# A change to a kernel

A Trainium2 kernel in raw Bass. Each change is traced through the code before it is run; then its result is given, and at the end why.

## The inputs

From the reference program:

~~~python
D_MODEL = 1024
BATCH = 1
SEQ = 256
DEPTH = 1
HEAD_DIM = 64
SWA_HEADS = 8
SWA_KV_HEADS = 2
SWA_WINDOW = 128
SWA_BLOCK = 128
RNN_WIDTH = D_MODEL
RNN_BLOCKS = 16
RNN_BLOCK_WIDTH = RNN_WIDTH // RNN_BLOCKS
RNN_CONV = 4
RGLRU_C = 8.0
MOBA_HEADS = 8
MOBA_BLOCK = 256
MOBA_TOPK = 3
NUM_BUCKETS = 32
MAX_DISTANCE = 2048
D_FF = 2816
FFN_CONV = 3
RMS_EPS = 1e-6
NEG_INF = -1e30
N_BRANCH = 3
SWA_Q = SWA_HEADS * HEAD_DIM
SWA_KV = SWA_KV_HEADS * HEAD_DIM
MOBA_W = MOBA_HEADS * HEAD_DIM
IN_WIDTHS = (SWA_Q, SWA_KV, SWA_KV, RNN_WIDTH, RNN_WIDTH, MOBA_W, MOBA_W, MOBA_W, N_BRANCH * D_MODEL)
IN_OFFSETS = tuple(sum(IN_WIDTHS[:i + 1]) for i in range(len(IN_WIDTHS) - 1))
D_IN = sum(IN_WIDTHS)
D_MIX = SWA_Q + RNN_WIDTH + MOBA_W
DEPTH_2 = 2
MEM_LEN = 256
CONV_D = D_MODEL
CONV_K = 31
N_HEADS = 8
V_DIM = 2 * HEAD_DIM
QK_D = N_HEADS * 2 * HEAD_DIM
ATTN_D = N_HEADS * V_DIM
Q_BLOCK = 128
N_BUCKETS = 32
MAX_DISTANCE_2 = 128
POOL_WINDOWS = (2, 4, 8, 16)
X_HEADS = 4
def setup_inputs(seed=0):
    out = dict(first_inputs(seed))
    for name, value in second_inputs(seed + 1).items():
        if name != "x":
            out[name + "_2"] = value
    return out
def setup_inputs(seed=0):
    import zlib
    import numpy as np
    out = dict(_drawn_inputs(seed))
    spreads = {}
    factors = {'norm_mix': 5.022,
     'norm_ffn': 2.702,
     'qnorm_a': 8.0,
     'knorm_a': 8.0,
     'sinks': 8.0,
     'rnn_conv_b': 7.56,
     'rnn_gate_a_b': 8.0,
     'rnn_gate_x_b': 8.0,
     'qnorm_c': 8.0,
     'knorm_c': 8.0,
     'ffn_conv_b': 6.599,
     'conv_dw_b_2': 2.894,
     'conv_ln_b_2': 6.385,
     'attn_lam_2': 5.036}
    for name, (base, spread) in spreads.items():
        noise = np.random.default_rng([zlib.crc32(name.encode()), seed]).standard_normal(out[name].shape)
        drawn = base * np.exp(spread * noise) if base else spread * noise
        out[name] = __import__('jax').numpy.asarray(drawn.astype(out[name].dtype))
    for name, factor in factors.items():
        out[name] = (out[name] * factor).astype(out[name].dtype)
    return out
~~~

## The kernel

This version passes the check below. Parts that the changes do not touch are left out, as marked.

~~~python
import math
from contextlib import ExitStack
import concourse.bass as bass
from concourse import mybir
F32 = mybir.dt.float32
F32R = mybir.dt.float32r
ALU = mybir.AluOpType
ACT = mybir.ActivationFunctionType
AX_X = mybir.AxisListType.X
P = 128
T = 256
TT = T // P
D = 1024
NF = D // P
DFF = 2816
HD = 64
LINE = 384
ROWS = P * (LINE + 1)
# ... lines 19 to 21 left out
CONV_K = 31
RNN_K = 4
FFN_K = 3
LAYERS = 2
UNIT_KT = 4
COLS = 256
# ... lines 28 to 33 stand in the diff
W_IN_1 = dict(qa=(0, 512), ka=(512, 128), va=(640, 128), xr=(768, 1024), yr=(1792, 1024), qc=(2816, 512),
              kc=(3328, 512), vc=(3840, 512), g=(4352, 3072))
W_IN_2 = dict(a=0, gt=1024, q=2048, k=3072, v=4096, pool=5120, gates=6144)
COL = {}
ROW_TILES = []
def _layout():
    def tile(parts):
        base = sum(n for n, _ in ROW_TILES)
        at = 0
# ... lines 43 to 61 left out
def plan(stop=None):
    S = []
    units = []
    readers = {}
    stat = [0]
# ... lines 67 to 70 left out
    def add(kind, **k):
        S.append((kind, k))
    def gemm(w, col, kts, x, evac, ft0=0, form="F", cols=COLS, side=(), src=None, **k):
# ... lines 74 to 77 left out
        for j in range(n):
            nk = min(per, kts - j * per)
            u = dict(k, n=len(units), w=w, col=col, kt0=j * per, nkt=nk, x=x, ft0=ft0, form=form, cols=cols,
                     pair=p["id"], first=j == 0, last=j == n - 1, src=src)
# ... lines 82 to 91 left out
    def order():
        seen, last, splits, raw = {}, None, [], []
        for kind, k in S:
            if k.get("s") is not None and k["s"] not in seen:
                seen[k["s"]] = last
                last = k["s"]
# ... lines 98 to 110 left out
    def split(buf, gen, src, fts=NF, ft0=0, **k):
# ... lines 112 to 136 left out
    def x_stats(key):
        flush_residual()
        s = new_stat()
        for p in range(4):
            add("square", key=key, src="x", p=p, v=xv[0])
        add("stat", key=key, s=s)
        add("rstd", key=key, s=s, out="RX")
# ... lines 144 to 178 left out
    def done(tag):
        return stop == tag
    def residual(key, form, **k):
        xv[0] += 1
        pending.append(dict(key=key, form=form, v=xv[0], **k))
# ... lines 184 to 201 left out
    first_mods, behind = [], []
    for n in range(3, NF):
        first, second, sums = mod_vector(n, initial, 2 * n)
        first_mods += [first, on_pe.pop(0), second] + behind
        behind = [sums]
    first_mods += on_pe + behind + [("mod_sum", dict(first=0, count=2 * NF, s=initial))]
# ... lines 208 to 213 stand in the diff
        add("bias_rows", which=i)
# ... lines 215 to 221 stand in the diff
    waiting, normed = [], []
    def qk_units(name, n, dst, gain):
        for j in range(n):
            s = new_stat()
            normed.append(s)
            b = len(normed) % 2
            k = dict(dst=dst, ft=2 * j, b=b, before=normed[-3] if len(normed) > 2 else None)
# ... lines 229 to 234 left out
            waiting.append(dict(dst=dst, ft=2 * j, gain=gain, s=s, b=b))
# ... lines 236 to 283 left out
    def mod_slots(chunks):
        slots, behind = [], []
        for n in chunks:
            s = new_stat()
            first, second, sums = mod_vector(n, s, 0)
# ... lines 289 to 302 left out
    first = len(moba) * 3 // 7
# ... lines 304 to 338 left out
        key = f"l{l}f{i}"
# ... lines 340 to 356 left out
    def z2(l, name, j, evac, form="F", **k):
        gemm("w_in_2", W_IN_2[name] + j * COLS, NF, ("H", f"l{l}m"), evac, form=form, l=l, **k)
    def mixer(l):
        key = f"l{l}m"
# ... lines 361 to 366 left out
        def keys_values():
            add("rstd_cols", key=key, s=new_stat())
            for j in range(4):
                z2(l, "k", j, "evac_scaled", dst="k", ft=2 * j, by=1.0)
            add("hankel", which=2, l=l, after=("unit", readers["HID"]))
            for j in range(4):
                z2(l, "v", j, "evac_v2", form="T", dst="v", c0=j * COLS)
            z2(l, "q", 0, "evac_scaled", dst="q", ft=0, by=HD ** -0.5)
# ... lines 375 to 381 stand in the diff
                add("window", l=l, g=g, gen=key + "p", after=after, s=new_stat())
            inputs(2)
            query(1)
            window(3)
            inputs(0)
            window(2)
            query(2)
            window(1)
# ... lines 390 to 406 left out
        last = collect(merge_attention)
# ... lines 408 to 436 left out
        key, mem = f"l{l}c", f"l{l}cm"
# ... lines 438 to 478 left out
def build(nc, a, out, scratch, marks, final, stop=None):
    steps, splits, raws, stat_before = plan(stop)
    ctx = ExitStack()
    sb = lambda name, shape, dt=F32: ctx.enter_context(nc.sbuf_tensor(name, shape, dt))
    RAWB = sb("raw_weights", [P, RAW, UNIT_KT, COLS])
    WH, WL = sb("weights_hi", [P, SPLIT, UNIT_KT, COLS], F32R), sb("weights_lo", [P, SPLIT, UNIT_KT, COLS], F32R)
    X, Y = sb("x_res", [P, NF, T]), sb("y", [P, NF, T])
    SQ = sb("squares", [P, NF, T])
    RX, RY, RQ = sb("rstd_x", [P, T]), sb("rstd_y", [P, T]), sb("rstd_q", [P, 2, T])
    RT = sb("rstd_tok", [P, TT])
    ASQ = sb("small_squares", [P, 2, 2, T])
    CT = sb("param_cols", [P, NCOLS])
    HALFB = sb("half_gate_bias", [P, 2 * NF])
    MODC = sb("mod_cols", [P, 48])
    ACC = sb("mod_partial", [P, 2, COLS])
    CC, SP4, QG = sb("silu_c", [P, NF]), sb("softplus4", [P, NF]), sb("qk_gains", [P, 4])
    ONES, IDENT, HEADS = (sb(n, [P, P]) for n in ("ones", "ident", "headsum"))
    EPS = sb("eps", [P, 4])
    LAM, SINK = sb("neg_lam", [P, LAYERS]), sb("neg_sinks", [P, 8])
    NM, DEN, RD, ES = sb("neg_max", [P, 4]), sb("den", [P, 4]), sb("rden", [P, 4]), sb("sink_exp", [P, 4])
    HH, HL = sb("h_hi", [P, NF, T], F32R), sb("h_lo", [P, NF, T], F32R)
    def overlay(**shapes):
        with ExitStack() as c:
            return {n: c.enter_context(nc.sbuf_tensor(n, *(s if isinstance(s, tuple) else (s,)), F32)
                                       if not isinstance(s, tuple) else nc.sbuf_tensor(n, s[0], s[1]))
# ... lines 504 to 519 left out
                  win=[P, 4, T + P])
    o_c = overlay(mh=([P, NF, T], R), ml=([P, NF, T], R), xq=[P, NF, T], xk=[P, NF, T], xv=[P, TT, D],
                  e3=[P, 2, 2, T], pt3=[P, 2 * 512], memt=[P, TT, D], memf=[P, NF, T],
                  msq=[P, NF, T], rm=[P, T])
    o_o = overlay(otok=[P, TT, D])
    o_b1["bt1"] = o_b1["rg"][:, 0]
    RT8 = sb("adapt_gain", [P, NF])
# ... lines 527 to 534 stand in the diff
    STAT = PB[:, 3, :]
    TURN = PB[:, 2, :]
    PV = PB[:, 2, :]
    names = [f"raw_landed{i}" for i in range(RAW)] + [
        "consts_in", "ident_in", "x_in", "bias_in", "small_in", "windows_in", "hankel_in", "line_out", "bias_rows", "mem_in", "rows_in", "blocks_in", "y_out",
        "weights_rounded", "weights_rest", "gemm_done", "act_drain", "vec_drain", "act_norm", "vec_norm", "pe_norm",
        "act_attn", "vec_attn", "pe_attn", "act_rnn", "vec_rnn", "pe_rnn", "act_ffn", "vec_ffn", "act_split",
        "vec_split", "act_conv", "vec_conv", "hidden_rest", "vec_mod", "c_in", "rows_in2", "act_gelu", "vec_gelu", "pe_mod", "act_setup", "vec_setup",
        "pe_setup", "pool_setup"]
    sems = {n: ctx.enter_context(nc.semaphore(n)) for n in names}
    count = {}
    def up(name, reached=None, by=1):
        count[name] = count.get(name, 0) + by
        if reached is not None:
            marks[reached] = (name, count[name])
        return count[name]
    def mark(reached, name):
        marks[reached] = (name, count[name])
    def at(*reached):
        assert reached in marks or not final, reached
        return marks.get(reached, (None, 1))[1]
    def done(reached):
        assert reached in marks or not final, reached
        name, value = marks.get(reached, (names[0], 1))
        return sems[name], value
# ... lines 560 to 566 left out
    BUF = {"x": X, "y": Y, "qa": o_b1["qa"], "ka": o_b1["ka"], "qc": o_b1["qc"], "kc": o_b1["kc"], "va": o_b1["va"],
           "vc": o_b1["vc"], "XC": o_b1["xc"], "q": o_m["q"], "k": o_m["k"], "v": o_m["v"], "xq": o_c["xq"],
           "xk": o_c["xk"], "xv": o_c["xv"], "memf": o_c["memf"], "pt": o_m["pu"][:].rearrange("p f t -> p (f t)").rearrange("p (b d) -> p b d", b=TT), "TMP": o_m["tmp2"],
           }
    def col(name, i=0, n=1):
        return CT[:, COL[name][0] + i:COL[name][0] + i + n]
# ... lines 573 to 579 stand in the diff
        wide = buf[:, i].rearrange("p k n -> p (k n)").rearrange("p (k n) -> p k n", n=u["cols"])
        return wide[:, 0:u["nkt"], :]
    def att(cfg, i):
        if cfg in ("swa", "moba"):
            q, k, v = (o_b1["qa"], o_b1["ka"], o_b1["va"]) if cfg == "swa" else (o_b1["qc"], o_b1["kc"], o_b1["vc"])
            kt = i // 2 if cfg == "swa" else i
            vcol = (lambda m: (i // 2) * HD) if cfg == "swa" else (lambda m: (2 * i + m) * HD)
            return dict(maps=2, q=[q[64 * m:64 * m + 64, i, :] for m in (0, 1)],
# ... lines 588 to 599 left out
        return dict(maps=1, q=[[q[:, 2 * i + f, :] for f in (0, 1)]], k=[[k[:, 2 * i + f, :] for f in (0, 1)]],
                    v=[[v[:, b, (2 * i + f) * P:(2 * i + f + 1) * P] for b in (0, 1)] for f in (0, 1)],
                    hank=None, E=o_c["e3"], PT=o_c["pt3"], o=q[:, 2 * i:2 * i + 2, :], causal=False, pack="cross",
                    hname=None)
# ... lines 604 to 610 left out
        src, f, gen = k["src"], k["f"], k["gen"]
# ... lines 612 to 630 left out
    def _(sp):
# ... lines 632 to 634 left out
        src = {"norm_mix": a["norm_mix"], "norm_ffn": a["norm_ffn"], "b_mod": a["b_mod"],
               "rnn_conv_w": a["rnn_conv_w"], "rnn_conv_b": a["rnn_conv_b"], "gate_a_b": a["rnn_gate_a_b"],
               "gate_x_b": a["rnn_gate_x_b"], "lambda": a["rnn_lambda"], "ffn_conv_w": a["ffn_conv_w"],
               "ffn_conv_b": a["ffn_conv_b"]}
# ... lines 639 to 643 left out
        def load_rows(tiles, sem, mark):
            for i in tiles:
                for name, at_, n in ROW_TILES[i][1]:
# ... lines 647 to 653 left out
                    first = used.get(name, 0)
# ... lines 655 to 658 left out
        for u in raws:
# ... lines 660 to 678 left out
            dst = RAWB[:, r % RAW, 0:u["nkt"], :] if u["src"] == "dup" else unit_of(RAWB, r % RAW, u)
            sem = f"raw_landed{r % RAW}"
            if u["src"] == "dup":
                for g in range(4):
                    c = u["col"] + (g // 2) * HD
                    sp.dma_start(dst[:, :, g * HD:(g + 1) * HD], w[:, :, c:c + HD]).then_inc(sems[sem], 16)
                    up(sem, ("landed", r), by=16)
            else:
                sp.dma_start(dst, w[:, :, u["col"]:u["col"] + u["cols"]]).then_inc(sems[sem], 16)
                up(sem, ("landed", r), by=16)
        sp.wait_ge(sems["act_setup"], at("otok"))
# ... lines 690 to 692 left out
    def _(pe):
        state = dict(att=None, scores=None)
        def stat_free(s):
            if stat_before.get(s) is not None:
                pe.wait_ge(*done(("stat_read", stat_before[s])))
        def pe_unit(u):
            xh, xl = xbuf(*u["x"])
# ... lines 700 to 710 stand in the diff
                    f = u["ft0"] + u["kt0"] + kt
# ... lines 712 to 719 stand in the diff
                        else:
                            mm = pe.matmul(ps[:, c, 0:u["cols"]], x[:, f, c * P:(c + 1) * P],
                                           unit_of(w, m, u)[:, kt, :], start=start, stop=stop_)
            mm.then_inc(sems["gemm_done"], 1)
            up("gemm_done", ("unit", u["n"]))
        def pe_window(k):
            ps, u, g = STAT.rearrange("p (a t) -> p a t", a=2), BUF["pt"], k["g"]
            stat_free(k["s"])
            pe.wait_ge(*done(("tm", "pt", k["l"], g * COLS)))
# ... lines 729 to 733 left out
            mm.then_inc(sems["pe_norm"], 1)
            up("pe_norm", ("stat", k["s"]))
        def pe_params(k):
# ... lines 737 to 739 left out
            else:
                pe.wait_ge(sems["rows_in2"], at("rows2"))
                pe.wait_ge(sems["act_setup"], at("lines_read"))
# ... lines 743 to 747 left out
        def pe_turn_x(k):
# ... lines 749 to 755 left out
        def pe_mod(u):
            if u["by"] == "vector":
                return
            pe.wait_ge(*done(("landed", u["raw"])))
            pe.wait_ge(sems["vec_setup"], at("cc"))
# ... lines 761 to 764 left out
            mm.then_inc(sems["pe_mod"], 1)
            up("pe_mod", ("free", u["raw"]))
            mark(("mod_cols", u["s"]), "pe_mod")
        def pe_mod_col(k):
            stat_free(k["s"])
            pe.wait_ge(sems["vec_mod"], at("mod_partial", k["turn"]))
            for i in range(2):
                mm = pe.matmul(STAT[:, k["at"] + i:k["at"] + i + 1], ACC[:, k["turn"] % 2, i * P:(i + 1) * P],
                               ONES[:, 0:1], start=True, stop=True)
            mm.then_inc(sems["pe_mod"], 1)
            up("pe_mod", ("mod_added", k["turn"]))
            mark(("mod_cols", k["s"]), "pe_mod")
# ... lines 777 to 782 stand in the diff
                               start=True, stop=True)
            mm.then_inc(sems["pe_setup"], 1)
            up("pe_setup", ("lines_ps",))
        def pe_stat(k):
            squares = o_c["msq"] if k["key"].endswith("cm") else SQ
            stat_free(k["s"])
            pe.wait_ge(sems["vec_setup"], at("ones"))
            for f in range(NF):
                pe.wait_ge(sems["act_norm"], at("sq", k["key"], f // 2))
# ... lines 792 to 797 stand in the diff
            pe.wait_ge(sems["act_drain"], at("sqy", k["s"], k["c"]))
            for f in (2 * k["c"], 2 * k["c"] + 1):
                mm = pe.matmul(STAT[:, 0:T], ONES[:], SQ[:, f, :], start=f == 0, stop=f == NF - 1)
            mm.then_inc(sems["pe_norm"], 1)
            up("pe_norm", ("stat", k["s"]) if k["c"] == 3 else None)
        def pe_rstd_cols(k):
            stat_free(k["s"])
            src = o_c["rm"] if k["key"].endswith("cm") else RX
            pe.wait_ge(sems["act_norm"], at("rstd", k["key"]))
            for t in range(TT):
                mm = pe.transpose(STAT[:, t * P:(t + 1) * P], src[:, t * P:(t + 1) * P], IDENT[:])
            mm.then_inc(sems["pe_norm"], 1)
            up("pe_norm", ("rt_ps", k["s"]))
        def pe_qk_norm(k):
            stat_free(k["s"])
            pe.wait_ge(sems["act_drain"], at("asq", k["dst"], k["ft"]))
            pe.wait_ge(sems["consts_in"], at("consts"))
            mm = pe.matmul(STAT[:, :], HEADS[:], ASQ[:, k["b"]].rearrange("p a t -> p (a t)"), start=True, stop=True)
            mm.then_inc(sems["pe_norm"], 1)
            up("pe_norm", ("stat", k["s"]))
        def pe_scores(k):
# ... lines 819 to 825 left out
                pe.wait_ge(sems["act_setup"], at("lines_read"))
            state["scores"] = (k["cfg"], k["i"])
            if k["cfg"] in ("swa", "moba"):
                pe.wait_ge(sems["vec_norm"], at("qk", "qa" if k["cfg"] == "swa" else "qc", k["i"] // 2 * 2))
                pe.wait_ge(sems["vec_norm"], at("qk", "ka", 0))
            elif k["cfg"][:4] == "diff":
                pe.wait_ge(sems["vec_drain"], at("fm", "q", int(k["cfg"][-1]), k["i"] // 2 * 2))
            else:
                pe.wait_ge(sems["vec_drain"], at("fm", "xq", int(k["cfg"][-1]), 2 * k["i"]))
                pe.wait_ge(sems["vec_drain"], at("fm", "xk", int(k["cfg"][-1]), 6))
            for qt in range(2):
                nk = P * (qt + 1) if c["causal"] else T
                for m in range(c["maps"]):
                    ps = scores_at(c, qt, m, nk)
# ... lines 840 to 905 left out
            mm.then_inc(sems["pe_norm"], 1)
# ... lines 907 to 912 left out
            mm.then_inc(sems["pe_norm"], 1)
            up("pe_norm", ("stat", k["s"]))
        def pe_mem_turn(k):
# ... lines 916 to 920 left out
            for half in range(2):
                if half:
                    pe.wait_ge(sems["vec_norm"], at("memf", f"l{k['l']}", 0))
# ... lines 924 to 928 left out
                mm.then_inc(sems["pe_norm"], 1)
                up("pe_norm", ("mem_ps", k["l"], half))
        def pe_finish(k):
            pe.wait_ge(sems["vec_norm"], at("x", last_x, 3))
            for p in last_pairs:
                pe.wait_ge(sems["act_drain"], at("evac", p))
            for t in range(TT):
                for f in range(NF):
# ... lines 937 to 943 stand in the diff
        for kind, k in steps:
            if kind in parts:
                parts[kind](k)
    @block.scalar
    def _(act):
        state = dict(rq=None)
        def hi(m):
# ... lines 951 to 953 left out
            act.wait_ge(*done(("landed", u["raw"])))
            if m >= SPLIT:
                act.wait_ge(sems["gemm_done"], at("unit", splits[m - SPLIT]["n"]))
            act.copy(unit_of(WH, m % SPLIT, u), unit_of(RAWB, u["raw"] % RAW, u)).then_inc(sems["weights_rounded"], 1)
            up("weights_rounded", ("rounded", m))
        def rstd(dst, src, scale, eps, sem, name, s):
            act.activation(dst, src, ACT.Ln, bias=EPS[:, eps:eps + 1], scale=scale).then_inc(sems[sem], 1)
            act.wait_ge(sems[sem], up(sem, ("stat_read", s)))
            act.activation(dst, dst, ACT.Exp, scale=-0.5).then_inc(sems[sem], 1)
            up(sem, name)
        def act_setup(k):
            act.wait_ge(sems["c_in"], at("c_in"))
            act.activation(o_set["sgc"][:], o_set["c_cols"][:], ACT.Tanh, scale=0.5).then_inc(sems["act_setup"], 1)
            act.wait_ge(sems["act_setup"], up("act_setup", ("c_tanh",)))
        def act_params(k):
# ... lines 969 to 971 left out
                act.copy(CT[:, at_:at_ + n], PBF[:, i * P:i * P + n]).then_inc(sems["act_setup"], 1)
                act.wait_ge(sems["act_setup"], up("act_setup", ("cols", k["part"])))
            if k["part"] == 0:
                act.activation(o_set["spt"][:, 0, :], col("lambda", 0, 8), ACT.Abs).then_inc(sems["act_setup"], 1)
                act.wait_ge(sems["act_setup"], up("act_setup"))
                act.activation(o_set["spt"][:, 0, :], o_set["spt"][:, 0, :], ACT.Exp, scale=-1.0).then_inc(sems["act_setup"], 1)
                act.wait_ge(sems["act_setup"], up("act_setup", ("sp_exp",)))
                act.mul(HALFB[:, 0:8], col("gate_a_b", 0, 8), 0.5).then_inc(sems["act_setup"], 1)
                act.wait_ge(sems["act_setup"], up("act_setup"))
                act.mul(HALFB[:, 8:16], col("gate_x_b", 0, 8), 0.5).then_inc(sems["act_setup"], 1)
                act.wait_ge(sems["act_setup"], up("act_setup", ("half_bias",)))
                act.wait_ge(sems["vec_setup"], at("lam_sum"))
                act.activation(o_set["lams"][:], o_set["lams"][:], ACT.Exp).then_inc(sems["act_setup"], 1)
                act.wait_ge(sems["act_setup"], up("act_setup", ("lam_exp",)))
        def act_bias(k):
            act.wait_ge(sems["pe_setup"], at("lines_ps"))
            for i in range(3):
                act.copy(o_set["lines"][:, i, :], PB[0:8, i, 0:LINE]).then_inc(sems["act_setup"], 1)
                act.wait_ge(sems["act_setup"], up("act_setup", ("lines_read",)))
        def act_log_exp(k):
            act.preload_act_table_set("natural_log_exp_and_others")
        def act_square(k):
            p = k["p"]
            of_x = k["src"] == "x"
            squares = SQ if of_x else o_c["msq"]
            act.wait_ge(*done(("x", k["v"], p) if of_x else ("memf", k["key"][:2], p // 2)))
            act.activation(squares[:, 2 * p:2 * p + 2, :], BUF[k["src"]][:, 2 * p:2 * p + 2, :],
                           ACT.Square).then_inc(sems["act_norm"], 1)
            up("act_norm", ("sq", k["key"], p))
        def act_rstd(k):
# ... lines 1002 to 1007 stand in the diff
                if k["after"] is not None:
                    act.wait_ge(sems["gemm_done"], at("unit", k["after"]))
                act.activation(HH[:, f, :], Y[:, f, :], ACT.Identity, bias=MODC[:, 8 * k["shift"] + f:8 * k["shift"] + f + 1]).then_inc(sems["act_split"], 1)
                up("act_split", ("split_hi", "H", k["key"], f))
        def act_split(k):
            h = xbuf(k["buf"], k["gen"])[0]
            f = k["f"]
            act.wait_ge(*done(ready_of(k)))
            if k["after"] is not None:
                act.wait_ge(sems["gemm_done"], at("unit", k["after"]))
            src = source(k)
            c = k.get("col")
            scale = 0.5 if k.get("half") else 1.0
            act.activation(h[:, k["ft0"] + f, :], src, ACT.Copy, scale=col(c[0], c[1] + f) if c else scale).then_inc(sems["act_split"], 1)
            up("act_split", ("split_hi", k["buf"], k["gen"], k["ft0"] + f))
        def act_evac_y(k):
            act.wait_ge(sems["gemm_done"], at("unit", k["last_unit"]))
            ft = k["ft"]
            if k["sq"] is None:
                act.copy(Y[:, ft:ft + 2, :], slot(k["id"])).then_inc(sems["act_drain"], 1)
                up("act_drain", ("evac", k["id"]))
                mark(("y", k["yk"], ft // 2), "act_drain")
                return
            act.activation(SQ[:, ft:ft + 2, :], slot(k["id"]), ACT.Square).then_inc(sems["act_drain"], 1)
            up("act_drain", ("sqy", k["sq"], ft // 2))
            for i in range(2):
                act.activation(Y[:, ft + i, :], slot(k["id"])[:, i, :], ACT.Copy,
                               scale=col(k["gain"][0], k["gain"][1] + ft + i)).then_inc(sems["act_drain"], 1)
                up("act_drain", ("evac", k["id"]))
            mark(("y", k["yk"], ft // 2), "act_drain")
        def act_evac_qk(k):
            act.wait_ge(sems["gemm_done"], at("unit", k["last_unit"]))
            b = k["b"]
            if k["before"] is not None:
                act.wait_ge(sems["pe_norm"], at("stat", k["before"]))
            act.activation(ASQ[:, b], slot(k["id"]), ACT.Square).then_inc(sems["act_drain"], 1)
            up("act_drain")
            mark(("asq", k["dst"], k["ft"]), "act_drain")
        def act_qk_norm(k):
            act.wait_ge(sems["pe_norm"], at("stat", k["s"]))
            if state["rq"] is not None:
                act.wait_ge(*done(state["rq"]))
            rstd(RQ[:].rearrange("p a t -> p (a t)"), STAT[:, :], 1.0 / HD, 0, "act_norm", ("rstd_q", k["s"]), k["s"])
# ... lines 1051 to 1057 stand in the diff
            c = att(k["cfg"], k["i"])
            act.wait_ge(sems["vec_attn"], at("max", k["cfg"], k["i"]))
            for qt in range(2):
                nk = P * (qt + 1) if c["causal"] else T
                for m in range(c["maps"]):
                    j = 2 * qt + m
                    logits = scores_at(c, qt, m, nk) if c["maps"] == 1 else c["E"][:, qt, m, 0:nk]
                    act.activation(c["E"][:, qt, m, 0:nk], logits, ACT.Exp, bias=NM[:, j:j + 1], accum_out=DEN[:, j:j + 1]).then_inc(sems["act_attn"], 1)
                    up("act_attn", ("exps", k["cfg"], k["i"]))
            if k["cfg"] == "swa":
                act.activation(ES[:], ES[:], ACT.Exp).then_inc(sems["act_attn"], 1)
                up("act_attn", ("sink_exp", k["cfg"], k["i"]))
        def act_turn(k):
# ... lines 1071 to 1073 left out
            act.copy(c["PT"][:, m * n:(m + 1) * n], TURN[:, 0:n]).then_inc(sems["act_attn"], 1)
# ... lines 1075 to 1095 left out
            act.copy(Y[:, s, :], slot(k["id"])).then_inc(sems["act_drain"], 1)
            up("act_drain")
            act.activation(SQ[:, s, :], slot(k["id"]), ACT.Square).then_inc(sems["act_drain"], 1)
# ... lines 1099 to 1104 left out
        def act_rnn_gate(k):
            f = k["f"]
            act.wait_ge(sems["pe_rnn"], at("gates", f))
            act.wait_ge(sems["act_setup"], at("half_bias"))
            if f >= 2:
                act.wait_ge(sems["vec_rnn"], at("m2", f - 2))
            for g in range(2):
                act.activation(o_b1["rg"][:, f % 2, g, :], STAT[:, g * T:(g + 1) * T], ACT.Tanh, scale=0.5,
                               bias=HALFB[:, 8 * g + f:8 * g + f + 1]).then_inc(sems["act_rnn"], 1)
# ... lines 1114 to 1123 left out
        def act_rnn_sqrt(k):
            for h in range(2):
                s = slice(4 * h, 4 * h + 4)
                act.wait_ge(sems["vec_rnn"], at("m2", 4 * h + 3))
                act.activation(o_b1["s_all"][:, s, :], o_b1["s_all"][:, s, :], ACT.Sqrt,
                               scale=0.25).then_inc(sems["act_rnn"], 1)
# ... lines 1130 to 1136 left out
            act.activation(gt, slot(k["id"]), ACT.Tanh, scale=0.5).then_inc(sems["act_drain"], 1)
# ... lines 1138 to 1143 left out
            act.wait_ge(sems["vec_drain"], at("evac", k["id"] - 1))
            act.activation(gt, gt, ACT.Tanh, scale=0.5).then_inc(sems["act_drain"], 1)
# ... lines 1146 to 1151 left out
        def act_up1(k):
# ... lines 1153 to 1159 left out
            act.copy(o_f1["up"][:, v, :, FFN_K - 1:], slot(k["id"])).then_inc(sems["act_drain"], 1)
# ... lines 1161 to 1163 left out
            for i in range(2):
                f = 22 * v + 2 * j + i
                act.activation(o_f1["uc"][:, j % 2, v, i, :], slot(k["id"])[:, i, :], ACT.Identity,
                               scale=col("ffn_conv_w", 44 * (FFN_K - 1) + f),
                               bias=col("ffn_conv_b", f)).then_inc(sems["act_drain"], 1)
# ... lines 1169 to 1183 left out
            act.wait_ge(sems["pe_norm"], at("stat", k["s"]))
# ... lines 1185 to 1190 left out
        def act_cln_var(k):
            act.wait_ge(sems["pe_norm"], at("stat", k["s"]))
            rstd(RY[:], STAT[:, 0:T], 1.0 / D, 1, "act_conv", ("cln_rstd", k["l"]), k["s"])
        def act_cln_out(k):
# ... lines 1195 to 1197 left out
            act.activation(Y[:, s, :], o_m["tmp2"][:, s, :], ACT.Tanh, scale=0.5).then_inc(sems["act_conv"], 1)
            up("act_conv", ("cln_tanh", l, p))
        def act_window(k):
            f = 2 * k["g"]
            act.wait_ge(sems["pe_norm"], at("stat", k["s"]))
            if k["after"] is not None:
                act.wait_ge(sems["gemm_done"], at("unit", k["after"]))
            act.copy(o_m["gh2"][:, f:f + 2, :], STAT.rearrange("p (a t) -> p a t", a=2)).then_inc(sems["act_split"], 1)
            up("act_split", ("split_hi", "G", k["gen"], f))
        def act_evac_pool_w(k):
            l, g = k["l"], k["g"]
            act.wait_ge(sems["gemm_done"], at("unit", k["last_unit"]))
            for i in range(2):
                f = 2 * g + i
                act.activation(o_m["gh2"][:, f, :], slot(k["id"])[:, i, :], ACT.Copy, scale=col(f"pscale{l}", f)).then_inc(sems["act_split"], 1)
                up("act_split", ("split_hi", "G", f"l{l}mq", f))
        def act_finish(k):
# ... lines 1215 to 1221 stand in the diff
                     rnn_sqrt=act_rnn_sqrt, evac_gate=act_evac_gate, evac_branch=act_gate_tanh, evac_glu=act_gate_tanh, evac_ffn_val=act_ffn_val, evac_up1=act_up1,
                     hid_split=act_hid_split, conv31=act_conv31, cln_mean=act_cln_mean, cln_var=act_cln_var,
                     cln_out=act_cln_out, window=act_window, evac_pool_w=act_evac_pool_w, finish=act_finish)
        for kind, k in steps:
            if kind == "presplit":
                hi(k["m"])
            if kind == "unit":
# ... lines 1229 to 1232 left out
    def _(dve):
        def lo(m):
# ... lines 1235 to 1238 left out
            dve.tensor_tensor(unit_of(WL, m % SPLIT, u), unit_of(RAWB, u["raw"] % RAW, u), unit_of(WH, m % SPLIT, u), ALU.subtract).then_inc(sems["weights_rest"], 1)
            up("weights_rest", ("rest", m))
            mark(("free", u["raw"]), "weights_rest")
        def vec_setup(k):
            V = "vec_setup"
            dve.wait_ge(sems["act_setup"], at("c_tanh"))
            sg = o_set["sgc"][:]
            dve.scalar_tensor_tensor(out=sg, in0=sg, scalar=1.0, in1=o_set["c_cols"][:], op0=ALU.add, op1=ALU.mult).then_inc(sems["vec_setup"], 1)
            dve.wait_ge(sems["vec_setup"], up("vec_setup"))
            dve.tensor_scalar(CC[:], sg, 0.5, None, ALU.mult).then_inc(sems["vec_setup"], 1)
            dve.wait_ge(sems["vec_setup"], up("vec_setup", ("cc",)))
            dve.memset(ONES[:], 1.0).then_inc(sems["vec_setup"], 1)
            dve.wait_ge(sems["vec_setup"], up("vec_setup", ("ones",)))
            dve.memset(EPS[:, 0:1], RMS_EPS).then_inc(sems["vec_setup"], 1)
            dve.wait_ge(sems["vec_setup"], up("vec_setup"))
            dve.memset(EPS[:, 1:2], LN_EPS).then_inc(sems["vec_setup"], 1)
            dve.wait_ge(sems["vec_setup"], up("vec_setup", ("eps",)))
            dve.memset(o_set["relb"][32:33, :], 1.0).then_inc(sems["vec_setup"], 1)
            dve.wait_ge(sems["vec_setup"], up("vec_setup", ("relb",)))
            dve.wait_ge(sems["small_in"], at("small"))
            dve.tensor_scalar(SINK[:], o_set["sinks_in"][:], -1.0, None, ALU.mult).then_inc(sems["vec_setup"], 1)
            dve.wait_ge(sems["vec_setup"], up("vec_setup"))
            lam = o_set["lamb"][:].rearrange("p (a two d) -> p a two d", two=2, d=HD)
            dve.tensor_tensor(o_set["lamp"][:], lam[:, :, 0, :], lam[:, :, 1, :], ALU.mult).then_inc(sems["vec_setup"], 1)
            dve.wait_ge(sems["vec_setup"], up("vec_setup"))
            dve.tensor_reduce(o_set["lams"][:], o_set["lamp"][:], AX_X, ALU.add).then_inc(sems["vec_setup"], 1)
            dve.wait_ge(sems["vec_setup"], up("vec_setup", ("lam_sum",)))
# ... lines 1266 to 1269 left out
                dve.tensor_copy(X[:, 2 * p:2 * p + 2, :].rearrange("p f t -> p (f t)"), GPF[:, 2 * p * T:(2 * p + 2) * T]).then_inc(sems["vec_setup"], 1)
                dve.wait_ge(sems["vec_setup"], up("vec_setup", ("x", 0, p)))
            dve.wait_ge(sems["act_setup"], at("sp_exp"))
            e, y, y2, s, t = (o_set["spt"][:, i, :] for i in range(5))
            dve.tensor_scalar(y, e, 2.0, None, ALU.add).then_inc(sems["vec_setup"], 1)
            dve.wait_ge(sems["vec_setup"], up("vec_setup"))
            dve.reciprocal(y, y).then_inc(sems["vec_setup"], 1)
            dve.wait_ge(sems["vec_setup"], up("vec_setup"))
            dve.tensor_tensor(y, y, e, ALU.mult).then_inc(sems["vec_setup"], 1)
            dve.wait_ge(sems["vec_setup"], up("vec_setup"))
            dve.tensor_tensor(y2, y, y, ALU.mult).then_inc(sems["vec_setup"], 1)
            dve.wait_ge(sems["vec_setup"], up("vec_setup"))
            dve.memset(s, 1.0 / 21).then_inc(sems["vec_setup"], 1)
            dve.wait_ge(sems["vec_setup"], up("vec_setup"))
            for n in range(19, 0, -2):
                dve.tensor_tensor(s, s, y2, ALU.mult).then_inc(sems["vec_setup"], 1)
                dve.wait_ge(sems["vec_setup"], up("vec_setup"))
                dve.tensor_scalar(s, s, 1.0 / n, None, ALU.add).then_inc(sems["vec_setup"], 1)
                dve.wait_ge(sems["vec_setup"], up("vec_setup"))
            dve.tensor_tensor(s, s, y, ALU.mult).then_inc(sems["vec_setup"], 1)
            dve.wait_ge(sems["vec_setup"], up("vec_setup"))
            dve.tensor_scalar(t, col("lambda", 0, 8), -1.0, 0.0, ALU.mult, ALU.max).then_inc(sems["vec_setup"], 1)
            dve.wait_ge(sems["vec_setup"], up("vec_setup"))
            dve.scalar_tensor_tensor(out=s, in0=s, scalar=2.0, in1=t, op0=ALU.mult, op1=ALU.add).then_inc(sems["vec_setup"], 1)
# ... lines 1294 to 1315 left out
        def vec_mod(u):
# ... lines 1317 to 1322 left out
            for kt in range(UNIT_KT):
                c = CC[:, u["kt0"] + kt:u["kt0"] + kt + 1]
                if kt == 0 and u["half"] == 0:
                    dve.tensor_scalar(acc, raw[:, kt, :], c, None, ALU.mult).then_inc(sems["vec_mod"], 1)
# ... lines 1327 to 1331 left out
        def vec_mod_sum(k):
            s = slice(k["first"], k["first"] + k["count"])
            dve.wait_ge(sems["pe_mod"], at("mod_cols", k["s"]))
            dve.wait_ge(sems["act_setup"], at("cols", 0))
            dve.tensor_tensor(MODC[:, s], STAT[:, 0:k["count"]], col("b_mod", k["first"], k["count"]), ALU.add).then_inc(sems["vec_mod"], 1)
            dve.wait_ge(sems["vec_mod"], up("vec_mod", ("stat_read", k["s"])))
        def vec_adapt(k):
            V = "vec_norm"
            a8 = RT8[:]
            dve.tensor_scalar(a8, MODC[:, 8 * k["scale"]:8 * k["scale"] + 8], 1.0, None, ALU.add).then_inc(sems["vec_norm"], 1)
            dve.wait_ge(sems["vec_norm"], up("vec_norm"))
            dve.tensor_tensor(a8, a8, col(k["norm"], 0, 8), ALU.mult).then_inc(sems["vec_norm"], 1)
            dve.wait_ge(sems["vec_norm"], up("vec_norm"))
            dve.wait_ge(sems["act_norm"], at("rstd", k["rstd"]))
            dve.wait_ge(sems["line_out"], at("lines_out"))
# ... lines 1347 to 1357 stand in the diff
            src = source(k)
            c = k.get("col")
            dve.wait_ge(sems["act_split"], at("split_hi", k["buf"], k["gen"], d))
            if c or k.get("half"):
                ins = dve.scalar_tensor_tensor(out=l_[:, d, :], in0=src, scalar=col(c[0], c[1] + f) if c else 0.5,
                                               in1=h[:, d, :], op0=ALU.mult, op1=ALU.subtract)
# ... lines 1364 to 1367 left out
        def vec_scaled_y(k):
# ... lines 1369 to 1373 left out
            dve.wait_ge(sems["act_norm"], at("rstd", k["key"] + "y"))
            dve.tensor_tensor(Y[:, s, :], Y[:, s, :], bc(RY[:]), ALU.mult).then_inc(sems["vec_norm"], 1)
# ... lines 1376 to 1391 left out
        def vec_rstd_cols(k):
            dve.wait_ge(sems["pe_norm"], at("rt_ps", k["s"]))
            dve.tensor_copy(RT[:], STAT.rearrange("p (t q) -> p t q", q=P)[:, 0:TT, 0]).then_inc(sems["vec_norm"], 1)
            dve.wait_ge(sems["vec_norm"], up("vec_norm", ("stat_read", k["s"])))
        def vec_evac_qk(k):
            dve.wait_ge(sems["act_drain"], at("asq", k["dst"], k["ft"]))
            dve.tensor_copy(BUF[k["dst"]][:, k["ft"]:k["ft"] + 2, :], slot(k["id"])).then_inc(sems["vec_drain"], 1)
            up("vec_drain", ("evac", k["id"]))
            mark(("qk_raw", k["dst"], k["ft"]), "vec_drain")
        def vec_qk_norm(k):
            d = BUF[k["dst"]][:, k["ft"]:k["ft"] + 2, :]
            dve.wait_ge(sems["act_norm"], at("rstd_q", k["s"]))
            dve.wait_ge(sems["vec_drain"], at("qk_raw", k["dst"], k["ft"]))
            dve.scalar_tensor_tensor(out=d, in0=d, scalar=QG[:, k["gain"]:k["gain"] + 1], in1=RQ[:], op0=ALU.mult, op1=ALU.mult).then_inc(sems["vec_norm"], 1)
            up("vec_norm", ("rq_read", k["s"]))
            mark(("qk", k["dst"], k["ft"]), "vec_norm")
        def vec_scaled(k):
            dve.wait_ge(sems["gemm_done"], at("unit", k["last_unit"]))
            dve.wait_ge(sems["act_norm"], at("rstd", k["x"][1]))
            dve.scalar_tensor_tensor(out=BUF[k["dst"]][:, k["ft"]:k["ft"] + 2, :], in0=slot(k["id"]), scalar=k["by"], in1=bc((o_c["rm"] if k["x"][0] == "M" else RX)[:]), op0=ALU.mult, op1=ALU.mult).then_inc(sems["vec_drain"], 1)
            up("vec_drain", ("evac", k["id"]))
            mark(("fm", k["dst"], k["l"], k["ft"]), "vec_drain")
# ... lines 1414 to 1420 stand in the diff
                mark(("tm", k["dst"], k["l"], c), "vec_drain")
        def vec_softmax(k):
            V, c = "vec_attn", att(k["cfg"], k["i"])
            M = c["maps"]
            dve.wait_ge(sems["pe_attn"], at("scores", k["cfg"], k["i"]))
            if M == 2:
# ... lines 1427 to 1536 left out
        def vec_rnn_mult(k):
            f = k["f"]
            t, sq, av = o_b1["s_all"][:, f, :], o_b1["rg"][:, f % 2, 0, :], o_b1["xr"][:, f, 0:T]
# ... lines 1540 to 1651 left out
        def vec_conv31(k):
            l = k["l"]
            pair = (k["f"], k["f"] + 1)
            added = {}
            dve.wait_ge(sems["act_conv"], at("conv0", l, k["f"] + 1))
            for j in range(1 + k["part"] * CONV_TAPS, 1 + (k["part"] + 1) * CONV_TAPS):
                for f in pair:
# ... lines 1659 to 1662 left out
                    dve.scalar_tensor_tensor(out=Y[:, f, :], in0=o_m["zp"][:, f, j:j + T], scalar=col(f"dw{l}", 8 * j + f), in1=Y[:, f, :], op0=ALU.mult, op1=ALU.add).then_inc(sems["vec_conv"], 1)
                    added[f] = up("vec_conv", ("conv_part", l, f, k["part"]))
            mark(("conv", l), "vec_conv")
        def vec_window(k):
            f = 2 * k["g"]
            dve.wait_ge(sems["act_split"], at("split_hi", "G", k["gen"], f))
            dve.tensor_tensor(o_m["gl2"][:, f:f + 2, :], STAT.rearrange("p (a t) -> p a t", a=2), o_m["gh2"][:, f:f + 2, :], ALU.subtract).then_inc(sems["vec_split"], 1)
            up("vec_split", ("split", "G", k["gen"], f))
            mark(("split", "G", k["gen"], f + 1), "vec_split")
            mark(("stat_read", k["s"]), "vec_split")
        def vec_pool_w(k):
            l, g = k["l"], k["g"]
# ... lines 1675 to 1681 stand in the diff
        def vec_cln_mean(k):
            dve.wait_ge(sems["act_conv"], at("mu", k["l"]))
            dve.wait_ge(sems["vec_conv"], at("conv", k["l"]))
            dve.tensor_tensor(Y[:], Y[:], bc(RY[:], NF), ALU.subtract).then_inc(sems["vec_conv"], 1)
            dve.wait_ge(sems["vec_conv"], up("vec_conv", ("centred", k["l"])))
        def vec_cln_out(k):
# ... lines 1688 to 1690 left out
            dve.tensor_tensor(Y[:, s, :], Y[:, s, :], bc(RY[:]), ALU.mult).then_inc(sems["vec_conv"], 1)
# ... lines 1692 to 1701 left out
        def vec_mem_turn(k):
            for half in range(2):
                dve.wait_ge(sems["pe_norm"], at("mem_ps", k["l"], half))
                dve.tensor_copy(o_c["memf"][:, 4 * half:4 * half + 4, :].rearrange("p f t -> p (f t)"), PBF[:, 0:1024]).then_inc(sems["vec_norm"], 1)
                up("vec_norm", ("memf", f"l{k['l']}", half))
        parts = dict(setup=vec_setup, params=vec_params, turn_x=vec_turn_x, mod=vec_mod, mod_sum=vec_mod_sum, adapt=vec_adapt, split=vec_split,
# ... lines 1708 to 1722 left out
    def _(pool):
# ... lines 1724 to 1739 left out
        def pool_bias_rows(k):
# ... lines 1741 to 1743 left out
            dst = bass.AP(tensor=scratch.tensor, offset=3 * 8 * LINE + i * 8 * ROWS, ap=[[ROWS, 8], [LINE + 1, P], [1, LINE]])
            pool.dma_start(dst, src).then_inc(sems["bias_rows"], 16)
            up("bias_rows", ("bias_rows",), by=16)
        def pool_hankel(k):
# ... lines 1748 to 1751 left out
            dst = o_m["hank2"] if k["which"] == 2 else o_b1["hank1"]
# ... lines 1753 to 1780 left out
        parts = dict(setup=pool_setup, bias=pool_bias, bias_rows=pool_bias_rows, hankel=pool_hankel, mem_load=pool_mem_load, hid_split=pool_hid_split, pads1=pool_blocks)
# ... lines 1782 to 1827 left out
~~~

## The check

Each version is built for the chip and then run in the instruction-level simulator with its race detector on. The run must end, and the outputs must be finite and agree with the reference within bounds. A version can fail by a data race, a semaphore race, a deadlock, NaN or inf, wrong values, a read of memory that it has not written, or a refusal by the build. The simulator fills memory that was never written with NaN and refuses most reads of bytes that still belong to an earlier tile.

## Change 1, to the kernel above

~~~diff
--- before.py
+++ after.py
@@ -28,6 +28,7 @@
 RAW = 6
 SPLIT = 4
 AHEAD = SPLIT - 1
+RING = 4
 CONV_PARTS = 10
 CONV_TAPS = (CONV_K - 1) // CONV_PARTS
 NEG = -1e30
@@ -208,6 +209,11 @@
     S += first_mods[:8]
     add("params", part=0)
     add("turn_x")
+    for p in range(4):
+        add("square", key="b1x", src="x", p=p, v=0)
+    add("x_stat")
+    add("log_exp")
+    add("x_rstd")
     S += first_mods[8:16]
     add("bias")
     for i in range(3):
@@ -215,7 +221,6 @@
     S += first_mods[16:]
     for m in range(AHEAD):
         add("presplit", m=m)
-    x_stats("b1x")
     add("adapt", key="b1h", rstd="b1x", shift=0, scale=1, norm="norm_mix", after=None, v=0)
     def z1(name, j, evac, form="F", cols=COLS, **k):
         gemm("w_in", W_IN_1[name][0] + j * COLS, NF, ("H", "b1h"), evac, form=form, cols=cols, **k)
@@ -375,7 +380,8 @@
         def queries_pool():
             after = readers.get("G")
             def inputs(j):
-                z2(l, "pool", j, "evac_v2", form="T", cols=2 * COLS, dst="pt", c0=j * COLS)
+                for c in (j, j + 1):
+                    z2(l, "pool", c, "evac_v2", form="T", dst="pt", c0=c * COLS)
             def query(j):
                 z2(l, "q", j, "evac_scaled", dst="q", ft=2 * j, by=HD ** -0.5)
             def window(g):
@@ -527,8 +533,8 @@
     MGS = {"b1": SQ[:], "m": o_m["pu"][:]}
     last_x = max([k["v"] for kind, k in steps if kind == "residual"], default=0)
     n_pairs = 1 + max([k["id"] for kind, k in steps if kind.startswith("evac")], default=-1)
-    last_pairs = [p for p in (n_pairs - 2, n_pairs - 1) if p >= 0]
-    GP = ctx.enter_context(nc.psum_tensor("gemm_ps", [P, 2, 2, 512], F32))
+    last_pairs = range(n_pairs - RING, n_pairs)
+    GP = ctx.enter_context(nc.psum_tensor("gemm_ps", [P, RING, 2, COLS], F32))
     PB = ctx.enter_context(nc.psum_tensor("misc_ps", [P, 4, 512], F32))
     GPF = GP[:].rearrange("p a b c -> p (a b c)")
     PBF = PB[:].rearrange("p a b -> p (a b)")
@@ -573,7 +579,7 @@
     def bc(ap, n=2):
         return ap.unsqueeze(1).to_broadcast([P, n, T])
     def slot(pid):
-        return GP[:, pid % 2, :, 0:T]
+        return GP[:, pid % RING]
     def unit_of(buf, i, u):
         if u["cols"] <= COLS:
             return buf[:, i, 0:u["nkt"], 0:u["cols"]]
@@ -700,11 +706,11 @@
             m = u["m"] % SPLIT
             pe.wait_ge(sems["weights_rest"], at("rest", u["m"]))
             if u["first"]:
-                if u["pair"] >= 2:
-                    pe.wait_ge(*done(("evac", u["pair"] - 2)))
+                if u["pair"] >= RING:
+                    pe.wait_ge(*done(("evac", u["pair"] - RING)))
                 else:
                     pe.wait_ge(sems["vec_setup"], at("x", 0, 3))
-            ps = GP[:, u["pair"] % 2, :, :]
+            ps = slot(u["pair"])
             tiles = u["cols"] // P if u["form"] == "F" else TT
             for kt in range(u["nkt"]):
                 for c in range(tiles):
@@ -712,8 +718,8 @@
                     if c == 0:
                         pe.wait_ge(*done(("split", *u["x"], f)))
                     for n, (w, x) in enumerate(((WH, xh), (WH, xl), (WL, xh))):
-                        start = u["first"] and kt == 0 and n == 0
-                        stop_ = u["last"] and kt == u["nkt"] - 1 and n == 2
+                        start = u["first"] and kt == 0 and n == 0 and c == 0
+                        stop_ = u["last"] and kt == u["nkt"] - 1 and n == 2 and c == tiles - 1
                         if u["form"] == "F":
                             mm = pe.matmul(ps[:, c, 0:T], w[:, m, kt, c * P:(c + 1) * P], x[:, f, :],
                                            start=start, stop=stop_)
@@ -777,6 +783,7 @@
         def pe_bias(k):
             pe.wait_ge(sems["bias_in"], at("bias_in"))
             pe.wait_ge(sems["vec_setup"], at("relb"))
+            pe.wait_ge(sems["act_norm"], at("rstd", "b1x"))
             pe.wait_ge(sems["act_setup"], at("cols", 0))
             for i in range(3):
                 mm = pe.matmul(PB[0:8, i, 0:LINE], o_set["relb"][:, 8 * i:8 * i + 8], o_set["onehot"][:, i, :],
@@ -792,6 +799,13 @@
                 mm = pe.matmul(STAT[:, 0:T], ONES[:], squares[:, f, :], start=f == 0, stop=f == NF - 1)
             mm.then_inc(sems["pe_norm"], 1)
             up("pe_norm", ("stat", k["s"]))
+        def pe_x_stat(k):
+            pe.wait_ge(sems["vec_setup"], at("ones"))
+            for f in range(NF):
+                pe.wait_ge(sems["act_norm"], at("sq", "b1x", f // 2))
+                mm = pe.matmul(TURN[:, 0:T], ONES[:], SQ[:, f, :], start=f == 0, stop=f == NF - 1)
+            mm.then_inc(sems["pe_norm"], 1)
+            up("pe_norm", ("x_stat",))
         def pe_ystat(k):
             if k["c"] == 0:
                 stat_free(k["s"])
@@ -937,7 +951,7 @@
                     mm = pe.transpose(GPF[:, t * D + f * P:t * D + (f + 1) * P], X[:, f, t * P:(t + 1) * P], IDENT[:])
             mm.then_inc(sems["pe_setup"], 1)
             up("pe_setup", ("out_ps",))
-        parts = dict(unit=pe_unit, window=pe_window, params=pe_params, turn_x=pe_turn_x, mod=pe_mod, mod_col=pe_mod_col, bias=pe_bias, stat=pe_stat, ystat=pe_ystat,
+        parts = dict(unit=pe_unit, window=pe_window, params=pe_params, turn_x=pe_turn_x, mod=pe_mod, mod_col=pe_mod_col, bias=pe_bias, stat=pe_stat, x_stat=pe_x_stat, ystat=pe_ystat,
                      rstd_cols=pe_rstd_cols, qk_norm=pe_qk_norm, scores=pe_scores, turn=pe_turn, pv=pe_pv,
                      subln=pe_subln, rnn_gate=pe_rnn_gate, cln_mean=pe_cln_mean, cln_var=pe_cln_var,
                      mem_turn=pe_mem_turn, finish=pe_finish)
@@ -1002,6 +1016,13 @@
             act.wait_ge(sems["pe_norm"], at("stat", k["s"]))
             rstd({"RX": RX, "RY": RY, "RM": o_c["rm"]}[k["out"]][:], STAT[:, 0:T], 1.0 / D, 0, "act_norm",
                  ("rstd", k["key"]), k["s"])
+        def act_x_rstd(k):
+            act.wait_ge(sems["pe_norm"], at("x_stat"))
+            act.wait_ge(sems["vec_setup"], at("eps"))
+            act.activation(RX[:], TURN[:, 0:T], ACT.Ln, bias=EPS[:, 0:1], scale=1.0 / D).then_inc(sems["act_norm"], 1)
+            act.wait_ge(sems["act_norm"], up("act_norm"))
+            act.activation(RX[:], RX[:], ACT.Exp, scale=-0.5).then_inc(sems["act_norm"], 1)
+            up("act_norm", ("rstd", "b1x"))
         def act_adapt(k):
             for f in range(NF):
                 act.wait_ge(sems["vec_norm"], at("adapted", k["key"], f))
@@ -1051,7 +1072,7 @@
             state["rq"] = ("rq_read", k["s"])
         def act_evac_v1(k):
             act.wait_ge(sems["gemm_done"], at("unit", k["last_unit"]))
-            act.copy(BUF[k["dst"]][:, :, k["c0"]:k["c0"] + k["cols"]], GP[:, k["id"] % 2, :, 0:k["cols"]]).then_inc(sems["act_drain"], 1)
+            act.copy(BUF[k["dst"]][:, :, k["c0"]:k["c0"] + k["cols"]], slot(k["id"])[:, :, 0:k["cols"]]).then_inc(sems["act_drain"], 1)
             up("act_drain", ("evac", k["id"]))
             mark(("tm", k["dst"], 0), "act_drain")
         def act_softmax(k):
@@ -1215,7 +1236,7 @@
             act.wait_ge(sems["pe_setup"], at("out_ps"))
             act.copy(o_o["otok"][:].rearrange("p t d -> p (t d)"), GPF).then_inc(sems["act_setup"], 1)
             act.wait_ge(sems["act_setup"], up("act_setup", ("otok",)))
-        parts = dict(setup=act_setup, params=act_params, bias=act_bias, log_exp=act_log_exp, square=act_square, rstd=act_rstd, adapt=act_adapt,
+        parts = dict(setup=act_setup, params=act_params, bias=act_bias, log_exp=act_log_exp, square=act_square, x_rstd=act_x_rstd, rstd=act_rstd, adapt=act_adapt,
                      split=act_split, evac_y=act_evac_y, evac_qk=act_evac_qk, qk_norm=act_qk_norm,
                      evac_v1=act_evac_v1, softmax=act_softmax, turn=act_turn, pv=act_pv, subln=act_subln,
                      evac_xr=act_evac_xr, evac_yr=act_evac_yr, gelu=act_gelu, rnn_gate=act_rnn_gate, rnn_in=act_rnn_in,
@@ -1347,11 +1368,13 @@
             for f in range(NF):
                 dve.scalar_tensor_tensor(out=Y[:, f, :], in0=X[:, f, :], scalar=a8[:, f:f + 1], in1=RX[:], op0=ALU.mult, op1=ALU.mult).then_inc(sems["vec_norm"], 1)
                 up("vec_norm", ("adapted", k["key"], f))
-            for f in range(NF):
-                dve.wait_ge(sems["act_split"], at("split_hi", "H", k["key"], f))
-                c = 8 * k["shift"] + f
-                dve.scalar_tensor_tensor(out=HL[:, f, :], in0=Y[:, f, :], scalar=MODC[:, c:c + 1], in1=HH[:, f, :], op0=ALU.add, op1=ALU.subtract).then_inc(sems["vec_norm"], 1)
-                up("vec_norm", ("split", "H", k["key"], f))
+                for g in ((f - 1,) if f < NF - 1 else (f - 1, f)):
+                    if g < 0:
+                        continue
+                    dve.wait_ge(sems["act_split"], at("split_hi", "H", k["key"], g))
+                    c = 8 * k["shift"] + g
+                    dve.scalar_tensor_tensor(out=HL[:, g, :], in0=Y[:, g, :], scalar=MODC[:, c:c + 1], in1=HH[:, g, :], op0=ALU.add, op1=ALU.subtract).then_inc(sems["vec_norm"], 1)
+                    up("vec_norm", ("split", "H", k["key"], g))
         def vec_split(k):
             h, l_ = xbuf(k["buf"], k["gen"])
             f, d = k["f"], k["ft0"] + k["f"]
@@ -1414,7 +1437,7 @@
         def vec_v2(k):
             dve.wait_ge(sems["gemm_done"], at("unit", k["last_unit"]))
             for t in range(TT):
-                dve.tensor_scalar(BUF[k["dst"]][:, t, k["c0"]:k["c0"] + k["cols"]], GP[:, k["id"] % 2, t, 0:k["cols"]], RT[:, t:t + 1], None, ALU.mult).then_inc(sems["vec_drain"], 1)
+                dve.tensor_scalar(BUF[k["dst"]][:, t, k["c0"]:k["c0"] + k["cols"]], slot(k["id"])[:, t, 0:k["cols"]], RT[:, t:t + 1], None, ALU.mult).then_inc(sems["vec_drain"], 1)
                 up("vec_drain", ("evac", k["id"]))
             mark(("tm", k["dst"], k["l"]), "vec_drain")
             for c in range(k["c0"], k["c0"] + k["cols"], COLS):
@@ -1675,7 +1698,7 @@
             dve.wait_ge(sems["gemm_done"], at("unit", k["last_unit"]))
             for i in range(2):
                 f = 2 * g + i
-                dve.wait_ge(sems["act_split"], at("split_hi", "G", f"l{l}mq", f))
+                dve.wait_ge(sems["act_split"], at("split_hi", "G", f"l{l}mq", 2 * g + 1))
                 dve.scalar_tensor_tensor(out=o_m["gl2"][:, f, :], in0=slot(k["id"])[:, i, :], scalar=col(f"pscale{l}", f), in1=o_m["gh2"][:, f, :], op0=ALU.mult, op1=ALU.subtract).then_inc(sems["vec_split"], 1)
                 up("vec_split", ("split", "G", f"l{l}mq", f))
             mark(("evac", k["id"]), "vec_split")
~~~

### Trace

1. The hunks in order.
 - `RING = 4` is a new constant.
 - Setup steps: four `square` steps on X, `x_stat`, `log_exp` and `x_rstd` come right after `turn_x`. The later `x_stats("b1x")` goes.
 - Pool inputs: each 512-column gemm becomes two 256-column gemms, c=j and j+1.
 - `GP` goes from [P,2,2,512] to [P,4,2,256]. `last_pairs` goes from two pairs to four.
 - `slot(pid)` is `GP[:, pid % 4]`.
 - `pe_unit`: the evac wait is on pair-4, and the start/stop flags are limited to c==0 and c==tiles-1.
 - `pe_bias` gains a wait on `rstd b1x`. `pe_x_stat` writes TURN (PB bank 2).
 - `act_x_rstd` reads TURN and writes RX.
 - `evac_v1` and `vec_v2` read through `slot`.
 - `vec_adapt` interleaves its two loops.
 - `vec_pool_w` waits for `2 * g + 1`.

2. PSUM space and views. The old GP is 2·2·512 = 2048 fp32 per partition; the new one is 4·2·256 = 2048, which is 8 KiB or four banks. With PB's four banks that makes eight, as before. `GPF` still has 2048 columns, so `turn_x` and `finish` (t·1024 + f·128, last end 2048) fit. A slot is 2·256·4 = 2048 bytes, exactly one bank if GP starts on a bank boundary as it did.

3. Do two accumulating halves in one bank destroy each other? The order is kt, then c, then n. At kt=0, c=0, n=0, start clears the bank's bits and overwrites columns 0..255. n=1 and n=2 add. At c=1, n=0 there is no start: bits of columns 256..511 are clear, so it overwrites; n=1,2 add. A middle trip, kt=2, has no start and adds everywhere. The last unit, in a pair of several units, has `u["first"]` false and ends with stop at c=1, n=2. The Trainium skill's PSUM page gives just this idiom: first_mm only on the first matmul in the bank and quadrant, the later group on disjoint columns. M is 128 in both forms, so all quadrants are cleared. For `va` (form T, 128 columns) the halves are columns 0..127 and 256..383; still disjoint. Steps between two units of a pair write STAT, TURN or PB, not this bank.

4. Slot reuse. Pairs 0..3 wait for `("x", 0, 3)`, the last DVE read of GPF from the setup. Pair 4 waits for evac 0, the previous owner of bank 0. Is the evac mark always after every reader? `evac_qk`: ACT squares, then DVE waits `asq` and copies, and DVE marks evac. `evac_y`: the last ACT read marks it. `pool_w`: DVE marks after its second read. The printed ones hold.

5. Two engines in one bank. Formerly i=0 and i=1 had separate banks. In `pool_w`, ACT reads i=0 then i=1, and DVE reading i=0 early would now meet ACT's i=1 read in one bank. The new wait is on `split_hi ... 2 * g + 1`, the increment of ACT's second read, so DVE starts afterwards. `vec_v2` and `evac_v1` are one engine each. `evac_glu`'s `evac id-1` wait concerns the neighbouring pair, in another bank. The bodies of the xr, yr, branch, glu and up1 drains are partly left out and decide nothing here.

6. `x_stat` on bank 2. An earlier user of PB: `params` part 0 through PBF, in bank 0. ACT's copies are each followed by a wait on their own count, and the squares come later on ACT. PE's `at("sq", "b1x", f // 2)` therefore follows them. f=0 waits square 0, f=7 square 3; start is at f=0, stop at f=7. ONES is waited for by `ones`.

7. `x_rstd`: it waits `x_stat` and `eps`; Ln writes RX, act_norm goes 4→5 with a wait, and Exp takes it to 6 as `rstd b1x`. The next bank 2 writer is `pe_bias` at i=2, which waits that mark. Operands are legal: ACT reads PSUM and writes SBUF.

8. Could the move deadlock? The chain: ACT x_rstd ← PE x_stat ← ACT squares ← DVE X copies ← PE turn_x. All these precede `first_mods[8:16]` and bias on each queue. The DVE wait for `sp_exp` is met by ACT `params`, ahead of the squares. ACT's `lam_sum` wait is met by `vec_setup`. PE reaches bias only after issuing x_stat. No cycle appears in the printed lines.

9. Removed waits. The old stat step held STAT through `stat_free`. The new step carries no `s`, so `order()` skips it, and the next stat user links back to `initial`, whose `stat_read` comes from `mod_sum`. Bank 3 stays guarded. `flush_residual` had nothing pending, so v=0 matches the X marks. SQ and RX are not overlays; whether setup stages anything in SQ stands in left-out lines.

10. `vec_adapt` by hand. f=0: Y0 written, adapted 0; g=-1 skipped. f=1: Y1, then wait split_hi 0, which ACT can give from adapted 0; HL0. f=4: Y4, then HL3. f=7: Y7 and adapted 7, then HL6 and HL7. All eight are done once. DVE's reread of Y[g] is ordered through ACT's wait on adapted g. ACT's `after` wait names an earlier PE unit, as it did. No cycle.

11. Pool chunks: inputs(2) gives c=2,3 and marks tm 512 and 768; window(3) needs 768 and window(2) needs 512. inputs(0) gives 0 and 256 before window(1). Column bases 512, 768, 0, 256 cover 1024 once, and 256-column units take the ordinary `unit_of` path. Were any 512-column gemm left elsewhere, `ps[:, c, 0:512]` would overrun; none is printed.

12. `finish`: PE now overwrites all four banks and waits `act_drain` for four pairs. That is right only if all four are drained by ACT. A closing projection to 1024 in 256-column pairs is exactly four `evac_y` pairs, which mark act_drain on both branches. The final plan lines are left out, but `x last_x 3` also follows those drains through the residual.

13. Running further ahead: PE may now lead drains by four pairs. ASQ is guarded by `before` (`stat` of two back), RQ by `rq_read`, and `gt` by `vec_drain`. `uc` double buffering is partly unseen.

14. Forecast: no printed fault. The riskiest access is the second half of a bank accumulating without start; the c==0 start, issued first, closes it. The bank sharing of ACT and DVE is closed in `pool_w` by the `2 * g + 1` wait. The remaining risk lies in unprinted drains. A pass is expected.

Verdict before the run: it passes the check (chance of passing: 77 in 100).

### Result

The version passed the check. It also gave the right result on a Trainium2 chip.

## Why change 1 passed

A near version failed with a data race:

~~~text
PsumBankConflict: PSUM bank conflict (core 0): DVE READ(gemm_ps) and the earlier Activation READ(gemm_ps) both use PSUM bank 2, partitions 0-31, and nothing orders them: the earlier instruction is Activation instruction #680 and engine DVE is only synchronized with Activation instructions through #679.
Prior Instruction I-24942 : ACT Activation out=[dt.float32r@gh2_set+1792:[[2048, 128], [1, 256]]] in=[dt.float32@gemm_ps_set+1280:[[2048, 128], [1, 256]], 0, dt.float32@param_cols_set+403:[[1014, 128], [1, 1]], 0] func=ActivationFunctionType.Copy  update:S[act_split]++1
[cut]
~~~

From that version to this one:

~~~diff
--- before.py
+++ after.py
@@ -1699,5 +1699,5 @@
             for i in range(2):
                 f = 2 * g + i
-                dve.wait_ge(sems["act_split"], at("split_hi", "G", f"l{l}mq", f))
+                dve.wait_ge(sems["act_split"], at("split_hi", "G", f"l{l}mq", 2 * g + 1))
                 dve.scalar_tensor_tensor(out=o_m["gl2"][:, f, :], in0=slot(k["id"])[:, i, :], scalar=col(f"pscale{l}", f), in1=o_m["gh2"][:, f, :], op0=ALU.mult, op1=ALU.subtract).then_inc(sems["vec_split"], 1)
                 up("vec_split", ("split", "G", f"l{l}mq", f))
~~~

The easiest place to break is `vec_pool_w`. The new layout `[P, RING, 2, COLS]` puts both halves of a slot in one 2 KiB bank: 2 × 256 × 4 = 2048 bytes. ACT's `act_evac_pool_w` reads half i=0, then half i=1, and DVE reads the same halves.

In the near version, DVE waited only for `split_hi` of its own `f`, so it could read half 0 while ACT was still reading half 1. The message shows this. ACT writes `gh2_set+1792` = 7 × 256, so f=7 and i=1. It reads `gemm_ps_set+1280` = 2 × 512 + 256, the second half of slot 2. DVE was ordered only through #679; #680 was unordered. The DVE instruction is not named but is likely the f=6 read. The wait on `2 * g + 1` covers ACT's last read of the pair.

Before change 1, `[P, 2, 2, 512]` gave each half its own bank, which protected the per-`f` wait. The deciding rule is in the message and in the Trainium skill's PSUM page: two engines may not use one bank and quadrant unordered, two reads included. That page measures such reads colliding on trn2; the near version on a chip is not run.

Accumulation in the shared bank holds because only the first matmul, `c == 0`, starts; the other half finds its bits clear and overwrites.

The trace in hindsight. Step 5 decided it: it saw that i=0 and i=1 now share a bank and closed the case with the `2 * g + 1` wait, the line whose absence failed in the near version. Step 3 closed the other real risk, the two groups in one bank. The recounts agree: 2048 fp32 per partition, four banks, and act_norm 4, 5, 6. Steps 5, 9, 12 and 13 rested partly on left-out lines: the drains, SQ during setup, and the closing projection. The simulator pass and the right result on the chip settle those doubts for this version as run, though they do not show which unseen line closes each.

To carry over. When a PSUM relayout puts two halves that had separate banks into one, recheck every pair of engines draining them: a wait for one half no longer suffices while the other engine still reads the second half, even if both only read.
